# A change to a kernel

A Trainium2 kernel in raw Bass. Each change is traced through the code before it is run; then its result is given, and at the end why.

## The inputs

From the reference program:

~~~python
D_MODEL = 1024
BATCH = 1
SEQ = 1024
DEPTH = 1
GRID_W = 64
CTX_LEN = 256
N_FOURIER_GROUPS = 4
FOURIER_GROUP_W = 128
FOURIER_W = N_FOURIER_GROUPS * FOURIER_GROUP_W
N_HEADS = 8
QK_NOPE = 64
QK_ROPE = 32
HEAD_QK = QK_NOPE + QK_ROPE
V_DIM = 64
Q_LORA = 256
KV_LORA = 128
MLA_W = N_HEADS * V_DIM
N_BRANCH = 2
D_FF = 4 * D_MODEL
D_IN = FOURIER_W + Q_LORA + KV_LORA + QK_ROPE + N_BRANCH * D_MODEL
ROPE_THETA = 10000.0
Q_BLOCK = 128
EPS = 1e-6
DEPTH_2 = 2
N_MEM = 256
D_MAIN = D_MODEL
N_POOL_GROUPS = 4
POOL_WINDOWS = (2, 4, 8, 16)
POOL_GROUP = D_MAIN // N_POOL_GROUPS
FOX_HEADS = 16
FOX_HEAD_DIM = D_MAIN // FOX_HEADS
MEM_HEADS = 4
MEM_HEAD_DIM = 128
D_MEM = MEM_HEADS * MEM_HEAD_DIM
D_MIX = D_MAIN + D_MEM
D_IN_2 = 2 * D_MIX
N_A = DEPTH_2 // 2
N_B = DEPTH_2 - N_A
ALPHA = (2 * DEPTH_2) ** 0.25
BETA = (8 * DEPTH_2) ** -0.25
LN_EPS = 1e-5
_drawn_inputs = setup_inputs
def setup_inputs(seed=0):
    out = dict(first_inputs(seed))
    for name, value in second_inputs(seed + 1).items():
        if name != "x":
            out[name + "_2"] = value
    return out
def setup_inputs(seed=0):
    import zlib
    import numpy as np
    out = dict(_drawn_inputs(seed))
    spreads = {}
    factors = {'ctx': 8.0,
     'c_ctx': 6.529,
     'norm1_g': 7.826,
     'b_gate': 8.0,
     'q_norm_g': 8.0,
     'w_qb': 3.868,
     'kv_norm_g': 8.0,
     'q_gain': 8.0,
     'k_gain': 8.0,
     'mem_2': 3.037,
     'w_mem_kv_2': 2.868,
     'pool_scale_2': 3.3}
    for name, (base, spread) in spreads.items():
        noise = np.random.default_rng([zlib.crc32(name.encode()), seed]).standard_normal(out[name].shape)
        drawn = base * np.exp(spread * noise) if base else spread * noise
        out[name] = __import__('jax').numpy.asarray(drawn.astype(out[name].dtype))
    for name, factor in factors.items():
        out[name] = (out[name] * factor).astype(out[name].dtype)
    return out
~~~

## The kernel

This version passes the check below. Parts that the changes do not touch are left out, as marked.

~~~python
import math
from contextlib import ExitStack
import concourse.bass as bass
import numpy as np
from concourse import mybir
ALU = mybir.AluOpType
ACT = mybir.ActivationFunctionType
AXX = mybir.AxisListType.X
F = mybir.dt.float32
R = mybir.dt.float32r
P = 128
T = 1024
CTX = 256
KEYS = T + CTX
D = 1024
KT = D // P
HALF = 512
PW = 1024
NH, NOPE, ROPE, VD = 8, 64, 32, 64
# ... lines 20 to 24 left out
FOX = 16
# ... lines 26 to 63 left out
def projections(h):
    i = h // 2
    if h == FOX - 1:
# ... lines 67 to 133 left out
def build(nc, d, out, upto=99, dbg=None):
    ctx = ExitStack()
    with ctx:
# ... lines 137 to 155 left out
        rs = sb("rs", [P, KEYS])
        rs0 = nc.sbuf_base - 4 * KEYS
# ... lines 158 to 161 left out
        krate, krows = small("krate", 40, [P, NH, 10]), small("krows", 120, [P, P])
        acc = sb("acc", [P, KEYS])
        accr = nc.alloc_sbuf_tensor_at("accr", [P, T], R, offset=nc.sbuf_base - 4 * KEYS)
        tmp, mrow, tmpr = [], [], []
        for i in range(2):
            tmp.append(sb(f"tmp{i}", [P, KEYS]))
            tmpr.append(nc.alloc_sbuf_tensor_at(f"tmpr{i}", [P, T], R, offset=nc.sbuf_base - 4 * KEYS))
            mrow.append(nc.alloc_sbuf_tensor_at(f"mrow{i}", [P, P], R, offset=nc.sbuf_base - 4 * CTX))
# ... lines 170 to 179 left out
        Mhi, Mlo = at("Mhi", 0, [P, KT, CTX], R), at("Mlo", 8, [P, KT, CTX], R)
        Mraw = at("Mraw", 16, [P, KT, CTX])
        Mw = [[at(f"Mw{i}{n}", (24, 32, 56)[i] + 4 * n, [P, PW], R) for n in range(2)] for i in range(3)]
        mks = [at("mks_hi", 40, [P, MH, CTX], R), at("mks_lo", 44, [P, MH, CTX], R)]
        mvs = [at("mvs_hi", 48, [P, 2, HALF], R), at("mvs_lo", 52, [P, 2, HALF], R)]
        XT = at("XT", 64, [P, KT, T])
        CT = at("CT", 96, [P, KT, CTX])
        HChi, HClo = at("HChi", 104, [P, KT, CTX], R), at("HClo", 112, [P, KT, CTX], R)
        adaE = [at(f"adaE{i}", (0, 16, 104, 138)[i], [P, 2, KT, 256]) for i in range(4)]
        adas = [at(f"adas{i}", 122 + 8 * i, [P, KT, 256]) for i in range(2)]
        erow = [rs[0:2, HALF * b:HALF * b + HALF] for b in range(2)]
        acc2 = at("acc2", 138, [P, 4096])
        ql, kvl, kr = at("ql", 64, [P, 2, T]), at("kvl", 72, [P, KEYS]), at("kr", 77, [P, KEYS])
        Fhi, Flo = at("Fhi", 90, [P, KT, FW], R), at("Flo", 106, [P, KT, FW], R)
        qnhi, qnlo = at("qnhi", 122, [P, 2, T], R), at("qnlo", 130, [P, 2, T], R)
        kvhi, kvlo = at("kvhi", 138, [P, KEYS], R), at("kvlo", 143, [P, KEYS], R)
# ... lines 196 to 199 left out
        krs = [at("kr_hi", 64, [P, KEYS], R), at("kr_lo", 69, [P, KEYS], R)]
        stg = [[at(f"stg{j}{n}", (64, 74)[j] + 4 * n, [P, T], R) for n in range(2)] for j in range(2)]
        vst = [at(f"vst{j}", (64, 74)[j], [P, NH, 2, P], R) for j in range(2)]
# ... lines 203 to 211 left out
        Ea = [[at(f"Ea{j}{n}", 64 + 20 * j + 10 * n, [P, 10, CTX], R) for n in range(2)] for j in range(2)]
        Va = [at(f"Va{j}", 104 + 5 * j, [P, 10, P], R) for j in range(2)]
        keyB = [(acc[:, 0:T], acc[:, T:KEYS]), (rs[:, 0:T], at("keyB1", 158, [P, CTX])[:, :])]
        qrate = at("qrate", 159, [P, KT, NH])
        o32 = [at(f"o32{j}", 114 + 4 * j, [P, T]) for j in range(2)]
        At = [at("At_hi", 0, [P, NG, T], R), at("At_lo", 16, [P, NG, T], R)]
        sg = [[rs[:, 0:T], acc[:, 0:T]], [at(f"sg{j}", 64 + 4 * j, [P, T])[:, :] for j in range(2)]]
# ... lines 219 to 224 left out
        pu = [rs[:, 0:T + 16], acc[:, 0:T + 16]]
# ... lines 226 to 230 left out
        Km = [[at(f"Km{j}{n}", 44 - 4 * j + n, [P, CTX], R) for n in range(2)] for j in range(2)]
# ... lines 232 to 237 left out
        SGm = rs[:, 0:T]
        maskc = tmp[1][:, KEYS - P:KEYS]
# ... lines 240 to 244 left out
        ET = [[at("ETa_hi", 36, [P, 6, CTX], R), at("ETa_lo", 42, [P, 6, CTX], R)],
              [at("ETb_hi", 80, [P, KT, CTX], R), at("ETb_lo", 88, [P, KT, CTX], R)]]
        other = tmp[0][:, T:KEYS]
        SG = (rs, acc)
# ... lines 249 to 255 left out
        ps = ctx.enter_context(nc.psum_tensor("ps", [P, 8 * HALF], F))
# ... lines 257 to 259 left out
        mk_d = scratch("mk_d", 2, 2, P, MH, CTX)
# ... lines 261 to 263 left out
        kn_d, kr_d = scratch("kn_d", 2, 4, P, KEYS), scratch("kr_d", 2, ROPE, KEYS)
        rate_d = scratch("rate_d", NH, KEYS)
        v_d = scratch("v_d", P, NH, 10, P)
        cum_d = scratch("cum_d", FOX, T)
# ... lines 268 to 270 left out
        def S(name):
            if name not in sems:
                sems[name] = ctx.enter_context(nc.semaphore(name))
            return sems[name]
# ... lines 275 to 279 left out
            if isinstance(i, int):
                t, i = t + tiles * i, 0
            n = T0[stage] + t
            eng.wait_ge(g_free[n % 2], n // 2 + 1 + (tiles // 2) * i + PRIMED["g_free"])
        def pair_of(stage, t):
            n = T0[stage] + t
            return G[n % 2], g_free[n % 2]
        def panels_done(eng, stage, per, i, j):
            eng.wait_ge(S("panel_done"), P0[stage] + per * i + j + 1)
        def pair(pe, stage, tiles, i, t):
            if isinstance(i, int):
                t, i = t + tiles * i, 0
            n = T0[stage] + t
            pe.wait_ge(g_free[n % 2], n // 2 + (tiles // 2) * i + PRIMED["g_free"])
            return G[n % 2]
        def whi_of(w, k):
            return w[:, k * HALF:(k + 1) * HALF]
        def wout_weights(kind, x):
            return (whi[x % 2], wlo[x % 2]) if kind == "w" else Mw[x % 3]
        def dft_weights(n):
            return (whi[n // 2 % 2], wlo[n // 2 % 2]) if WAVES[n] == "C" else Sw[n // 2 % 2]
        def pm_buf(g, t):
            return pa[1]
        def pool_count(g, t, s):
            return g * (g + 1) + t * (g + 1) + s + 1
        PRIMED = {"mk_stored": 1, "mv_stored": 1, "y_lo": 1, "n2_acc": 1, "g_free": 1}
        PV = ps[:, 4 * HALF:6 * HALF]
        def mm3(o, wh, wl, xh, xl, start, stop):
            nc.tensor.matmul(o, wh, xh, start=start, stop=False)
            nc.tensor.matmul(o, wh, xl, start=False, stop=False)
            return nc.tensor.matmul(o, wl, xh, start=False, stop=stop)
        def others(r0):
            return slice(64 - r0, 128 - r0)
        SLOTS = 8 * NH
        LAST_QUERIES = (slice(0, 768), slice(768, T))
        def keys_of(g):
# ... lines 316 to 321 stand in the diff
            return ORDER.index(stage) <= upto
        def sp_program(sp):
            def load_panel(stage, per, i, j):
                if isinstance(i, int):
                    j, i = j + per * i, 0
                n = P0[stage] + LEAD + j
                q = n + per * i
                sp.wait_ge(S("split"), q - 1)
                for to, of in placed(raw[n % 2], q) if isinstance(i, int) else [(raw[n % 2][:, :], d["w"][q + STREAM_GAP])]:
                    sp.dma_start(to, of).then_inc(S(f"loaded{n % 2}"), 16)
            def stream(q):
                if q < P0["gates"]:
                    return 16 + q
                if q >= P0["mlp"]:
                    return STREAM_GAP + q
                if q < P0["wout"]:
                    return 16 + STREAM_GAP + q
                kind, t = WOUT[q - P0["wout"]]
                return t if kind == "m" else 16 + STREAM_GAP + P0["wout"] + t
            def placed(buf, q):
                if P0["dft"] <= q < P0["merge"]:
                    n = q - P0["dft"]
                    return [(buf[:, :], d["w"][DFT_AT + n // 2 + (4 if WAVES[n] == "S" else 0)])]
                if P0["merge"] <= q < P0["wout"]:
                    t = q - P0["merge"]
                    return [(buf[:, 0:HALF], wf_d[t].rearrange("p b c -> p (b c)")),
                            (buf[:, HALF:PW], d["w"][16 + STREAM_GAP + q][:, HALF:PW])]
                p0 = P0["gates"]
                if q < p0:
                    return [(buf[:, :], d["w"][stream(q)])]
                g0 = 16 + p0
                if q < P0["dft"]:
                    heads = d["w"][g0:g0 + 32:4].rearrange("h p c -> p h c")
                    if q == p0 + 2:
                        return [(buf[:, HALF * k:HALF * k + HALF].rearrange("p (h c) -> p h c", c=NOPE), heads[:, :, QK * k:QK * k + NOPE]) for k in range(2)]
                    if q == p0 + 3:
# ... lines 358 to 384 left out
                h = [kq_panel(h) for h in range(FOX)].index(m)
# ... lines 386 to 421 left out
            if on("gates"):
# ... lines 423 to 437 left out
                def store_prep(n):
# ... lines 439 to 445 left out
                    for m in range(2):
                        if kind == "kctx":
                            sp.dma_start(kn_d[m].rearrange("i p c -> p i c")[:, :, T:KEYS], f32(stg[j][m][:, :]).rearrange("p (i c) -> p i c", c=CTX)).then_inc(done, 16)
# ... lines 449 to 464 left out
                for t in range(16):
# ... lines 466 to 489 left out
                    if t == 13:
                        sp.wait_ge(S("rates"), 9)
                        sp.dma_start(rate_d.rearrange("h (t p) -> (h t) p", p=P), krows[0:NH * 10, :]).then_inc(S("rate_stored"), 16)
            if on("mla"):
# ... lines 494 to 501 left out
                def head_rates(h):
                    for b, c in zip(keyB[h % 2], (slice(0, T), slice(T, KEYS))):
# ... lines 504 to 536 left out
            if on("mla"):
                for h in range(NH - 2):
# ... lines 539 to 542 left out
                    sp.wait_ge(S("ml_out"), 12 * (h + 1) - 2)
                    head_v(h + 2)
            if on("merge"):
                sp.wait_ge(S("gate_stored"), 16 * 16)
                for t in range(8):
                    if t == 0:
                        sp.wait_ge(S("ml_x"), maxima_ahead(SLOTS))
                    if t == 1:
                        sp.wait_ge(S("ml_out"), 12 * NH - 2)
# ... lines 552 to 612 left out
            if on("forget"):
# ... lines 614 to 621 left out
                sp.dma_start(cum_d, ncum[0:FOX, :]).then_inc(S("cum_stored"), 16)
# ... lines 623 to 627 left out
            if on("fox"):
# ... lines 629 to 641 left out
                for h in range(FOX):
                    if h + 1 < FOX:
# ... lines 644 to 646 left out
                    elif h + 1 < FOX:
                        load_panel("fox", 25, 0, gate_panel(h // 2 + 1))
                    if h + 1 < FOX:
# ... lines 650 to 653 left out
                sp.wait_ge(S("fx_out"), 3 * (4 * (FOX - 1) + 2) + 1)
# ... lines 655 to 666 left out
        def pool_program(gp):
            def twice(n):
                two = [P0["gates"] + 2, P0["gates"] + 3] + list(range(P0["merge"], P0["wout"])) + [P0["fox"] + kq_panel(h) for h in range(FOX)]
# ... lines 670 to 756 left out
        def pe_program(pe):
# ... lines 758 to 836 left out
            square_columns(KT, KEYS // P)
            for _ in lat0:
                pass
            norm_rows("n1c", rlat[:, KT:KEYS // P], 2, 6)
            if on("lat"):
                for t in range(1, 4):
# ... lines 843 to 845 left out
                    else:
# ... lines 847 to 850 left out
                        o = ps[:, (2 + t) * HALF:(2 + t) * HALF + CTX]
                        done(blocks(o, wh, wl, HChi, HClo, range(KT), True, True, w=CTX))
# ... lines 853 to 868 left out
            if on("gates"):
# ... lines 870 to 884 left out
                def latent_sums():
# ... lines 886 to 888 left out
                    for t in range(KEYS // P):
                        last = nc.tensor.matmul(ps[:, 5 * HALF + t:5 * HALF + t + 1], tmp[1][:, t * P:t * P + P], onesf[:, 0:1], start=True, stop=True)
                        if t == KEYS // P - 1:
# ... lines 892 to 896 left out
                    for t in range(KEYS // P):
                        last = nc.tensor.matmul(ps[:, c0 + 18 + t:c0 + 19 + t], tmp[0][NOPE:QK, t * P:t * P + P], onesf[NOPE:QK, 0:1], start=True, stop=True)
                        if t == KEYS // P - 1:
# ... lines 900 to 916 left out
                def head_tile(n):
# ... lines 918 to 928 left out
                    for c in range(2):
# ... lines 930 to 939 left out
                        elif kind == "kctx":
                            for i in range(2):
                                w = slice(P * (2 * c + i), P * (2 * c + i) + P)
                                last = mm3(o[:, CTX * i:CTX * i + CTX], KV[0][:, w], KV[1][:, w], kvhi[:, T:KEYS], kvlo[:, T:KEYS], True, True)
# ... lines 944 to 947 left out
                def square_sums(n):
# ... lines 949 to 953 left out
                    for c in range(4 if kind == "kctx" else 2):
                        if kind == "kctx":
                            row, o, cs = 16 + 2 * c, ps[0:HEAD_ROWS, 6 * HALF:6 * HALF + CTX], slice(CTX * c, CTX * c + CTX)
# ... lines 957 to 970 left out
                norm_rows("latkv", rlat, KEYS // P, 4)
# ... lines 972 to 974 left out
                for n in range(len(PREP)):
                    if n == 13:
                        pe.wait_ge(S("rates"), 7)
                        nc.tensor.transpose(ps[0:NH * 10, 6 * HALF:6 * HALF + P], krate[:, :, :].rearrange("p h t -> p (h t)"), ident[:, :]).then_inc(S("rates"), 1)
# ... lines 979 to 1036 left out
            if on("mla"):
                pe.wait_ge(S("consts"), 32)
                def scores(t):
# ... lines 1040 to 1047 left out
                    for c0, c1, o in ((0, HALF, 2 * (t % 2)), (HALF, T, 2 * (t % 2) + 1), (T, KEYS, 4)):
# ... lines 1049 to 1052 left out
                        if c0 == T and t:
                            pe.wait_ge(S("ml_x"), context_read(t - 1))
                            if t >= 4:
                                pe.wait_ge(S("ml_out"), 3 * ((t - 4) // 2) + 3)
# ... lines 1057 to 1068 left out
                def values(u):
# ... lines 1070 to 1073 left out
                    pe.wait_ge(S("ml_x"), context_read(min(2 * u + 3, SLOTS - 1)))
                    o = ps[:, 4 * HALF + CTX:5 * HALF]
# ... lines 1076 to 1078 left out
                    last.then_inc(S("ml_out"), 1)
# ... lines 1080 to 1087 left out
                for t in range(SLOTS):
# ... lines 1089 to 1095 left out
                flips(SLOTS - 1)
                inverse_rows(NH - 1, SLOTS, 0)
                values(4 * NH - 1)
            if on("merge"):
# ... lines 1100 to 1125 left out
                pe.wait_ge(S("ml_x"), maxima_ahead(SLOTS))
                attention_part(0, range(3))
                pe.wait_ge(S("ml_inv"), 3 * NH + 1)
# ... lines 1129 to 1133 left out
            if on("wout"):
# ... lines 1135 to 1137 left out
                def memory_keys(j, l, hd):
# ... lines 1139 to 1142 left out
                    done(blocks(ps[:, b:b + CTX], wh, wl, Mhi, Mlo, range(KT), True, True, w=CTX))
# ... lines 1144 to 1210 left out
            def mem_tiles(l):
                st = f"mem{l + 1}"
                for t in range(7):
                    wh, wl = panel(st, 7, 0, t)
                    o = pair(pe, st, 7, 0, t)
                    if t == 0:
                        for x in range(2):
                            if l and x == 0:
                                pe.wait_ge(S("fx_x"), CHUNKS * FOX - 2)
                            elif l:
                                pe.wait_ge(S("fx_inv"), 3 * FOX)
# ... lines 1222 to 1234 left out
            def mem_heads(l, tiles, begun):
# ... lines 1236 to 1244 left out
                def scores(u):
# ... lines 1246 to 1251 left out
                    for q in range(2):
                        c = slice(P * (2 * p + q), P * (2 * p + q) + P)
                        last = mm3(ps[:, 4 * HALF + CTX * q:4 * HALF + CTX * q + CTX], Qm[h % 2][0][:, c], Qm[h % 2][1][:, c],
                                   Km[h % 2][0][:, :], Km[h % 2][1][:, :], True, True)
                    last.then_inc(S("mem_s"), 1)
                def flips(u):
# ... lines 1258 to 1260 left out
                    for kt in range(2):
                        for q in range(2):
                            c = 6 * HALF + CTX * kt + P * q
                            last = nc.tensor.transpose(ps[:, c:c + P], Em[u % 2][:, q, P * kt:P * kt + P], ident[:, :])
                    last.then_inc(S("mem_t"), 1)
                def values(u):
# ... lines 1267 to 1270 left out
                    o = ps[:, 7 * HALF + CTX * (u % 2):7 * HALF + CTX * (u % 2) + CTX]
# ... lines 1272 to 1292 left out
            def out_proj(l):
# ... lines 1294 to 1349 left out
                for n, (b, col_) in enumerate(((6, mean), (4, var))):
                    pe.wait_ge(S("ln_col"), 4 * l + (1, 4)[n])
                    for t in range(KT):
                        c = b * HALF + P * t
                        last = nc.tensor.matmul(ps[:, c:c + P], col_[:, t:t + 1].to_broadcast([P, P]), ident[:, :], start=True, stop=True)
# ... lines 1355 to 1388 left out
            if on("fox"):
                def half_free(m, s):
# ... lines 1391 to 1397 left out
                    h = [kq_panel(h) for h in range(FOX)].index(m - 1)
# ... lines 1399 to 1452 left out
                def values(h, p):
# ... lines 1454 to 1456 left out
                    if p == 0:
                        pe.wait_ge(S(f"head_v{h % 2}"), 8 * NH + 16 * (h // 2) + 16)
                    if h or p:
                        pe.wait_ge(S("fx_out"), 3 * (4 * h + p))
                    for kt in range(n + 1):
                        c0 = P if kt == n else 0
                        for x in range(2):
                            last = nc.tensor.matmul(ps[:, 5 * HALF + c0:5 * HALF + CTX], Vx[h % 2][:, kt, :], E[x][:, kt, c0:CTX],
# ... lines 1465 to 1479 left out
                for h in range(FOX):
                    steps = half_tiles(h)
                    share = FILL if h < FOX - 2 else FILL_LAST
# ... lines 1483 to 1493 left out
                    if h == FOX - 1:
# ... lines 1495 to 1498 left out
                    if h == FOX - 1:
# ... lines 1500 to 1545 left out
        def act_program(act):
            def copy(dst, src, sem, func=ACT.Copy, **kw):
                nc.scalar.activation(dst, src, func, **kw).then_inc(sem, 1)
# ... lines 1549 to 1566 left out
            def context_squares(a):
                for k in (a, a + 1):
                    if k >= 2:
                        act.wait_ge(S("sq_acc"), 8 + k - 1)
                    copy(tmp[k % 2][:, T:KEYS], CT[:, k, :], S("sq"), ACT.Square)
# ... lines 1572 to 1582 left out
            root(act, "n1c", rlat[:, KT:KEYS // P])
            apply_act(act, "n1c", KT, CTX, lambda k: HChi[:, k, :], lambda k: scc[:, k:k + 1], lambda k: modc[:, k:k + 1], c0=T)
            if on("lat"):
                for t in range(4):
# ... lines 1587 to 1590 left out
                    else:
                        r, dst = ((slice(0, P), kvl), (slice(64, QK), kr))[t - 2]
                        copy(dst[r, 0:T], g[r, :], free)
                        copy(dst[r, T:KEYS], ps[r, (2 + t) * HALF:(2 + t) * HALF + CTX], S("lat_ctx"))
# ... lines 1595 to 1612 left out
            if on("gates"):
# ... lines 1614 to 1665 left out
                for n in range(len(PREP)):
# ... lines 1667 to 1678 left out
                    if n == 13:
                        act.wait_ge(S("rates"), 8)
                        copy(krows[0:NH * 10, :], ps[0:NH * 10, 6 * HALF:6 * HALF + P], S("rates"))
                    head_tile(n)
                for t in range(tiles_by(len(PREP) - 1), 16):
                    gate(t)
            if on("dft"):
                for t in range(KT):
                    act.wait_ge(S("dft_s"), t + 1)
                    copy(Phi[:, t, :], ps[:, P_BANK[t] * HALF:(P_BANK[t] + 1) * HALF], S("dft_hi"))
                act.wait_ge(S("wf_moved"), STAGED + 64)
                copy(W64[0:96, :], w64, S("dft_hi"))
                panels_done(act, "dft", 8, 0, 6)
                for b in range(2):
                    copy(Y1[0][:, b, :], ps[:, (4 + b) * HALF:(5 + b) * HALF], S("dft_hi"))
                copy(row, ps[0:1, 7 * HALF:8 * HALF], S("dft_hi"))
                act.wait_ge(S("dft_lo"), made_low("ze"))
                for r in (0, 32):
                    copy(E64[r:r + 4, 0:HALF], ps[0:4, 6 * HALF:7 * HALF], S("dft_hi"))
                panels_done(act, "dft", 8, 0, 7)
                for b in range(2):
                    copy(Y2[0][:, b, :], ps[:, (2 + b) * HALF:(3 + b) * HALF], S("dft_hi"))
                act.wait_ge(S("dft_s"), 9)
                copy(Y1c[:, :, 0:1], ps[:, 7 * HALF:7 * HALF + 2].rearrange("p (b x) -> p b x", x=1), S("dft_hi"))
                for r in (0, 32):
                    copy(E64[r:r + 4, HALF:HALF + 1], ps[0:4, 7 * HALF + 2:7 * HALF + 3], S("dft_hi"))
            if on("mla"):
                act.wait_ge(S("wf_moved"), STAGED + 96)
                act.wait_ge(S("consts"), 32)
                copy(identr[:, :], ident[:, :], S("identr"))
                copy(onesr[:, :], onesf[:, :], S("identr"))
                def flip_hi(t):
                    u = t // 2
                    if u >= 2:
                        act.wait_ge(S("ml_out"), 3 * (u - 2) + 1)
                    for g in range(3):
                        k = keys_of(g)
                        act.wait_ge(S("ml_t"), 3 * t + g + 1)
                        copy(Ea[u % 2][0][:, k[0]:k[-1] + 1, P * (t % 2):P * (t % 2) + P],
# ... lines 1718 to 1729 stand in the diff
                    copy(At[0][:, i, :], o32[i % 2][:, :], S("ml_at"))
                def last_pair_hi():
                    for n, c in enumerate(LAST_QUERIES):
                        act.wait_ge(S("ml_inv"), 3 * NH + n)
                        copy(At[0][:, 3, c], o32[1][:, c], S("ml_at"))
                for t in range(SLOTS):
                    if t:
                        flip_hi(t - 1)
                    exps(t)
                    if t >= 3 and t % 2:
                        other_half((t - 3) // 2)
                    if t >= 16 and t % 16 == 4:
                        pair_hi(t // 16 - 1)
                flip_hi(SLOTS - 1)
                other_half(4 * NH - 1)
                last_pair_hi()
            if on("merge"):
                act.wait_ge(S("ml_at"), 10)
                for t in range(9):
                    if t < 8:
                        act.wait_ge(S("dft_s"), t + 10)
                        if t >= 2:
                            act.wait_ge(S("y_full"), t - 1)
                        copy(p2c[t % 2][:, :], pair_of("merge", 2 * t)[0][:, HALF:T], S("dft_hi"))
                    if t:
                        act.wait_ge(S("y_full"), t)
                        copy(Yhi[:, t - 1, :], mmA[1 - t % 2][:, :], S("y_hi"))
            if on("wout"):
                def memory_keys(l, hd):
                    panels_done(act, "wout", 24, 0, WOUT.index(("m", 8 * l + hd)))
                    if hd == 0:
                        act.wait_ge(S("mk_stored"), 32 * l + PRIMED["mk_stored"])
                    b = (6 + hd % 2) * HALF
                    copy(mks[0][:, hd, :], ps[:, b:b + CTX], S("mk_hi"))
                def memory_values(l):
                    panels_done(act, "wout", 24, 0, WOUT.index(("m", 8 * l + 7)))
# ... lines 1766 to 1826 left out
            def mem_heads(l):
# ... lines 1828 to 1831 left out
                def exps(u):
# ... lines 1833 to 1836 left out
                    for q in range(2):
                        x = 8 * (h % 2) + 2 * p + q
                        copy(Em[u % 2][:, q, :], ps[:, 4 * HALF + CTX * q:4 * HALF + CTX * q + CTX], S("mem_exp"), ACT.Exp, scale=SCALE["mem"],
# ... lines 1840 to 1887 left out
            def out_proj(l):
# ... lines 1889 to 1892 left out
                copy(rs[:, 0:T], ps[:, 4 * HALF:6 * HALF], S("ln_sh"), scale=1.0 / P)
# ... lines 1894 to 1911 left out
                if l == 0:
# ... lines 1913 to 1915 left out
                    copy(rs[:, 0:T], ps[:, 4 * HALF:6 * HALF], S("ln_sh"))
# ... lines 1917 to 1927 left out
            if on("forget"):
                r = slice(0, FOX)
# ... lines 1930 to 1948 left out
            if on("fox"):
# ... lines 1950 to 1969 left out
                    else:
                        act.wait_ge(S("cum"), 1)
                        if x >= 2:
                            act.wait_ge(S("fx_yg"), x - 1)
                        copy(SG[x % 2][:, c], g, S("fx_sig"), ACT.Tanh, scale=0.5)
                def exps(h, qt):
                    x = 8 * (h % 2) + qt
                    act.wait_ge(S("fx_x"), CHUNKS * h + first_chunk(qt) + chunks_of(qt))
                    e = tmp[qt % 2][:, 0:P * qt + P]
                    copy(e, e, S("fx_e"), ACT.Exp, scale=-1.0, bias=neg_max[:, x:x + 1], accum_out=row_sum[:, x:x + 1])
                def flip_hi(h, qt):
                    p = qt // 2
                    if 4 * h + p >= 2:
                        act.wait_ge(S("fx_out"), 3 * (4 * h + p) - 5)
                    for x in range(chunks_of(qt)):
                        n = CHUNKS * h + first_chunk(qt) + x
                        k0, k1 = 4 * x, min(4 * x + 4, qt + 1)
                        act.wait_ge(S("fx_t"), n + 1)
                        b = (3 + n % 2) * HALF
                        copy(ET[p % 2][0][:, k0:k1, P * (qt % 2):P * (qt % 2) + P], ps[:, b:b + P * (k1 - k0)].rearrange("p (k q) -> p k q", q=P), S("fx_hi"))
                def other_half(h, p):
                    o = others(64 * (h % 2))
                    r = slice(64 * (h % 2), 64 * (h % 2) + 64)
                    act.wait_ge(S("fx_out"), 3 * (4 * h + p) + 1)
                    copy(other[r, :], ps[o, 5 * HALF:5 * HALF + CTX], S("fx_out"))
                for x in (("kq", 0, 0), ("kq", 0, 1), ("gate", 0, 0), ("gate", 0, 1)):
                    project(*x)
                for h in range(FOX):
                    before = projections(h - 1)[2:] if h else []
                    mine = projections(h)[0:2]
                    for qt in range(8):
                        if qt:
                            flip_hi(h, qt - 1)
                        exps(h, qt)
                        if qt in (3, 5, 7):
                            other_half(h, qt // 2 - 1)
# ... lines 2006 to 2012 stand in the diff
            if on("mem2"):
                mem_heads(1)
            if on("out2"):
                out_proj(1)
        def dve_program(dve):
            def sub(lo, x, hi, sem):
                nc.vector.tensor_tensor(lo, x, f32(hi), ALU.subtract).then_inc(sem, 1)
            def tt(o, a, b, op, sem):
                nc.vector.tensor_tensor(o, a, b, op).then_inc(sem, 1)
            nc.vector.memset(onesf[:, :], 1.0).then_inc(S("memsets"), 1)
            c = 0
            for name, places in PRIMED.items():
                for sem in ([S(name)] if name != "g_free" else [S(f"{name}{b}") for b in range(2)]):
                    for _ in range(places):
                        nc.vector.memset(primes[:, c:c + 1], 0.0).then_inc(sem, 1)
                        c += 1
            dve.wait_ge(S("silu"), 1)
            pairs = lambda x: x.rearrange("p (x k) -> p k x", x=2)
            tt(silc[:, :].rearrange("p (k x) -> p k x", x=2), pairs(cols[:, 0:16]), pairs(sigc[:, :]), ALU.mult, S("silu"))
            dve.wait_ge(S("silu"), 2)
            def ada(c, dst, sil0, sem, wait_self):
                for k in range(KT):
                    o = dst
                    w_ = adas[c % 2][:, k, :]
                    s_ = silc[:, 2 * k + sil0:2 * k + sil0 + 1]
                    if k == 0:
                        ins = nc.vector.tensor_scalar(o, w_, s_, None, ALU.mult)
                    else:
                        dve.wait_ge(S("ada_link"), wait_self(k))
                        ins = nc.vector.scalar_tensor_tensor(o, w_, s_, o, ALU.mult, ALU.add)
                    ins.then_inc(S("ada_link") if k < KT - 1 else S(sem), 1)
            dve.wait_ge(S("x_loaded"), 16)
            for k in range(KT):
                dve.wait_ge(S("sq"), k + 1)
                if k == 0:
                    nc.vector.tensor_copy(acc[:, 0:T], tmp[0][:, 0:T]).then_inc(S("sq_acc"), 1)
# ... lines 2049 to 2051 left out
            def context_squares(a):
                for k in (a, a + 1):
                    dve.wait_ge(S("sq"), 8 + k + 1)
                    if k == 0:
                        nc.vector.tensor_copy(acc[:, T:KEYS], tmp[0][:, T:KEYS]).then_inc(S("sq_acc"), 1)
                    else:
                        dve.wait_ge(S("sq_acc"), 8 + k)
                        tt(acc[:, T:KEYS], acc[:, T:KEYS], tmp[k % 2][:, T:KEYS], ALU.add, S("sq_acc"))
# ... lines 2060 to 2082 left out
            mean_square(dve, "n1c", rlat[:, KT:KEYS // P], ps[:, m6 + KT:m6 + KEYS // P], D)
            dve.wait_ge(S("norm_rows"), 2)
            apply_dve(dve, "n1c", KT, lambda k: CT[:, k, :], CTX, lambda k: HClo[:, k, :], lambda k: HChi[:, k, :], ps[:, 6 * HALF:6 * HALF + CTX], c0=T)
            if on("f"):
# ... lines 2087 to 2117 left out
                tt(kvl[:, :], kvl[:, :], ps[:, 4 * HALF:4 * HALF + KEYS], ALU.mult, S("lat_rows_read"))
# ... lines 2119 to 2137 left out
            if on("gates"):
# ... lines 2139 to 2164 left out
                def rates():
# ... lines 2166 to 2168 left out
                    tt(qrate[:, :, :], sums[:, :, 0:NH], lat_ms[:, :, :].to_broadcast([P, KT, NH]), ALU.add, S("rates"))
                    for a, b, c in ((0, KT, NH), (KT, 10, 2 * NH)):
                        nc.vector.scalar_tensor_tensor(krate[:, :, a:b], sums[:, 0:b - a, c:c + NH].rearrange("p t h -> p h t"), 1.0 / QK,
                                                       kr_ms[:, :, a:b].to_broadcast([P, NH, b - a]), ALU.mult, ALU.add).then_inc(S("rates"), 1)
# ... lines 2173 to 2193 left out
                        nc.vector.memset(f32(E64[0:96, :]), 0.0).then_inc(S("dft_lo"), 1)
                dve.wait_ge(S("dft_hi"), made_high("w64"))
                sub(W64[32:64, :], tmp[0][32:64, 0:T], W64[32:64, :], S("dft_lo"))
                dve.wait_ge(S("dft_lo"), made_low("m2"))
                flat = lambda x: x[:, :, :, :].rearrange("p t b c -> p (t b c)")
                dve.wait_ge(S("wf_moved"), STAGED + 64)
                nc.vector.scalar_tensor_tensor(flat(Wm), flat(Wa), keep, flat(Wb), ALU.mult, ALU.subtract).then_inc(S("dft_lo"), 1)
                dve.wait_ge(S("dft_lo"), made_low("wm"))
                tt(flat(Wa), flat(Wa), flat(Wb), ALU.add, S("dft_lo"))
                for b in range(2):
                    dve.wait_ge(S("dft_hi"), made_high(f"y1{b}"))
                    sub(Y1[1][:, b, :], ps[:, (4 + b) * HALF:(5 + b) * HALF], Y1[0][:, b, :], S("dft_lo"))
                dve.wait_ge(S("dft_hi"), made_high("e1"))
                sub(E64[64:68, 0:HALF], ps[0:4, 6 * HALF:7 * HALF], E64[0:4, 0:HALF], S("dft_lo"))
                for b in range(2):
                    dve.wait_ge(S("dft_hi"), made_high(f"y2{b}"))
                    sub(Y2[1][:, b, :], ps[:, (2 + b) * HALF:(3 + b) * HALF], Y2[0][:, b, :], S("dft_lo"))
                dve.wait_ge(S("dft_hi"), made_high("ce1"))
                sub(Y1c[:, :, 1:2], ps[:, 7 * HALF:7 * HALF + 2].rearrange("p (b x) -> p b x", x=1), Y1c[:, :, 0:1], S("dft_lo"))
                sub(E64[64:68, HALF:HALF + 1], ps[0:4, 7 * HALF + 2:7 * HALF + 3], E64[0:4, HALF:HALF + 1], S("dft_lo"))
            if on("mla"):
                def row_max(t):
                    h, qt = t // 8, t % 8
                    col_ = neg_max[:, 8 * (h % 2) + qt:8 * (h % 2) + qt + 1]
                    x0 = maxima_ahead(t)
                    parts = ((T, KEYS, 4, 3), (0, T, 2, 2)) if t % 2 else ((0, HALF, 0, 1), (HALF, T, 1, 2), (T, KEYS, 4, 3))
                    if t >= 2:
                        dve.wait_ge(S("ml_t"), 3 * (t - 1))
                    if qt == 0:
                        dve.wait_ge(S(f"ml_qk{h % 2}"), 128 * (h // 2) + 160)
                    top = mx[:, 16 + qt:17 + qt]
                    for n, (c0, c1, o, made) in enumerate(parts):
                        dve.wait_ge(S("ml_s"), 3 * t + made)
                        if n:
                            dve.wait_ge(S("ml_x"), x0 + n)
                        rate = keyB[h % 2][1] if c0 == T else keyB[h % 2][0][:, c0:c1]
# ... lines 2230 to 2236 stand in the diff
                        k = keys_of(g)
                        c = slice(P * (t % 2), P * (t % 2) + P)
                        dve.wait_ge(S("ml_hi"), 3 * t + g + 1)
                        sub(Ea[u % 2][1][:, k[0]:k[-1] + 1, c], ps[:, (5 + g) * HALF:(5 + g) * HALF + P * len(k)].rearrange("p (k q) -> p k q", q=P),
                            Ea[u % 2][0][:, k[0]:k[-1] + 1, c], S("ml_lo"))
# ... lines 2242 to 2249 stand in the diff
                    nc.vector.reciprocal(inv_sum[:, x], row_sum[:, x]).then_inc(S("ml_inv"), 1)
# ... lines 2251 to 2257 stand in the diff
                    dve.wait_ge(S("ml_at"), 2 * i + 1)
                    sub(At[1][:, i, :], o32[i % 2][:, :], At[0][:, i, :], S("ml_at"))
                def last_product(n):
                    c = LAST_QUERIES[n]
# ... lines 2262 to 2268 stand in the diff
                        dve.wait_ge(S("ml_at"), 8)
# ... lines 2270 to 2285 stand in the diff
                add(4 * NH - 1)
                last_product(1)
                last_pair_lo()
            if on("merge"):
                def fourier_part(t):
                    f, free = pair_of("merge", 2 * t)
                    m, c = mmA[t % 2], 7 * HALF + 2 * t
                    dve.wait_ge(S("dft_s"), t + 10)
                    nc.vector.tensor_reduce(m[:, HALF:HALF + 1], ps[:, c:c + 2], AXX, ALU.add).then_inc(S("dft_lo"), 1)
                    dve.wait_ge(S("dft_hi"), made_high(f"f{t}"))
                    tt(m[:, 0:HALF], f[:, 0:HALF], p2c[t % 2][:, :], ALU.add, S("dft_lo"))
                    tt(m[:, T - 1:HALF:-1], f[:, 1:HALF], p2c[t % 2][:, 1:HALF], ALU.subtract, free)
                def low_part(t):
                    dve.wait_ge(S("y_hi"), t + 1)
                    sub(Ylo[:, t, :], mmA[t % 2][:, :], Yhi[:, t, :], S("y_lo"))
                for t in range(8):
                    m = mmA[t % 2]
                    fourier_part(t)
                    if t:
                        low_part(t - 1)
                    dve.wait_ge(S(f"sg_loaded{t % 2}"), 32 * (t // 2) + 32)
                    evicted(dve, "merge", 16, 0, 2 * t)
                    dve.wait_ge(S("dft_lo"), made_low(f"s{t}"))
                    tt(m[:, :], m[:, :], sg[t % 2][0], ALU.mult, S("dft_lo"))
                    panels_done(dve, "merge", 8, 0, t)
                    g, free = pair_of("merge", 2 * t + 1)
                    if t:
                        dve.wait_ge(S("y_full"), t)
                    tt(mm2[:, :], g, sg[t % 2][1], ALU.mult, free)
                    evicted(dve, "merge", 16, 0, 2 * t + 1)
                    dve.wait_ge(S("dft_lo"), made_low(f"g{t}"))
                    tt(m[:, :], m[:, :], mm2[:, :], ALU.add, S("y_full"))
                low_part(7)
            if on("wout"):
                def memory_keys(l, hd):
                    dve.wait_ge(S("mk_hi"), 4 * l + hd + 1)
                    b = (6 + hd % 2) * HALF
                    sub(mks[1][:, hd, :], ps[:, b:b + CTX], mks[0][:, hd, :], S("mk_lo"))
# ... lines 2324 to 2427 left out
            def mem_heads(l):
                st = f"mem{l + 1}"
                n0, h0 = PAIRS * l, 8 * l
                def row_max(u):
                    h, p = divmod(u, 4)
                    x = 8 * (h % 2) + 2 * p
                    top = mx[:, 16 + 2 * (u % 2):18 + 2 * (u % 2)]
                    dve.wait_ge(S("mem_s"), n0 + u + 1)
                    nc.vector.reduce_max(top, ps[:, 4 * HALF:5 * HALF].rearrange("p (q k) -> p q k", q=2), AXX).then_inc(S("mem_max"), 1)
                    dve.wait_ge(S("mem_max"), 2 * (n0 + u) + 1)
                    nc.vector.tensor_scalar(neg_max[:, x:x + 2], top, -SCALE["mem"], None, ALU.mult).then_inc(S("mem_max"), 1)
# ... lines 2439 to 2486 left out
            def out_proj(l):
                st = f"out{l + 1}"
                nc.vector.memset(ln_eps, LN_EPS).then_inc(S("memsets"), 1)
                s_row = rs[:, 0:T]
# ... lines 2491 to 2571 left out
                def scaled(k):
# ... lines 2573 to 2575 left out
                    tt(tmp[k % 2][:, 0:T] if l == 0 else Z[:, k, :], Z[:, k, :], rs[:, 0:T] if l == 0 else ps[:, 4 * HALF:6 * HALF], ALU.mult, S("ap_t"))
# ... lines 2577 to 2601 left out
            if on("forget"):
                r = slice(0, FOX)
# ... lines 2604 to 2614 left out
                nc.vector.memset(rs[r, 0:T], 1.0).then_inc(S("gate_log"), 1)
# ... lines 2616 to 2620 left out
                nc.vector.tensor_tensor_scan(ncum[r, :], rs[r, 0:T], acc[r, 0:T], 0.0, ALU.mult, ALU.add).then_inc(S("cum"), 1)
                token_values(1)
            if on("fox"):
# ... lines 2624 to 2641 left out
                def row_max(h, qt, x):
                    col_ = neg_max[:, 8 * (h % 2) + qt:8 * (h % 2) + qt + 1]
# ... lines 2644 to 2650 left out
                        dve.wait_ge(S("fx_x"), n)
                    c0, c1 = HALF * x, min(HALF * x + HALF, (qt + 1) * P)
                    b = (n % 3) * HALF
                    nc.vector.tensor_tensor_reduce(tmp[qt % 2][:, c0:c1], ps[:, b:b + c1 - c0], ncB[:, c0:c1], -1.0, col_ if x else 3e38, ALU.add,
                                                   ALU.min, col_).then_inc(S("fx_x"), 1)
                def flip_lo(h, qt, x):
                    p = qt // 2
                    n = CHUNKS * h + first_chunk(qt) + x
                    k0, k1 = 4 * x, min(4 * x + 4, qt + 1)
                    dve.wait_ge(S("fx_hi"), n + 1)
                    b = (3 + n % 2) * HALF
                    c = slice(P * (qt % 2), P * (qt % 2) + P)
                    sub(ET[p % 2][1][:, k0:k1, c], ps[:, b:b + P * (k1 - k0)].rearrange("p (k q) -> p k q", q=P), ET[p % 2][0][:, k0:k1, c], S("fx_lo"))
                def add(h, p):
                    r = slice(64 * (h % 2), 64 * (h % 2) + 64)
                    dve.wait_ge(S("fx_out"), 3 * (4 * h + p) + 2)
                    if h == 0 and p == 0:
                        dve.wait_ge(S("fx_vst"), 32)
                    tt(Y32[r, h // 2, CTX * p:CTX * p + CTX], ps[r, 5 * HALF:5 * HALF + CTX], other[r, :], ALU.add, S("fx_out"))
                def gate(i):
                    dve.wait_ge(S("fx_inv"), 3 * (2 * i + 2))
                    dve.wait_ge(S("fx_g"), 2 * i + 2)
                    nc.vector.scalar_tensor_tensor(Y32[:, i, :], Y32[:, i, :], 0.5, SG[i % 2][:, 0:T], ALU.mult, ALU.mult).then_inc(S("fx_yg"), 1)
                for x in (("kq", 0, 0), ("kq", 0, 1), ("gate", 0, 0), ("gate", 0, 1)):
                    project(*x)
                for h in range(FOX):
                    r = slice(64 * (h % 2), 64 * (h % 2) + 64)
                    before = projections(h - 1)[2:] if h else []
                    mine = projections(h)[0:2]
                    for qt in range(8):
                        for x in range(chunks_of(qt)):
                            row_max(h, qt, x)
                        for x in range(chunks_of(qt - 1) if qt else 0):
                            flip_lo(h, qt - 1, x)
                        if qt in (3, 5, 7):
                            add(h, qt // 2 - 1)
# ... lines 2687 to 2695 stand in the diff
                    nc.vector.reciprocal(inv_sum[:, x], row_sum[:, x]).then_inc(S("fx_inv"), 1)
                    for x in range(2):
                        flip_lo(h, 7, x)
                    add(h, 3)
                    dve.wait_ge(S("fx_inv"), 3 * h + 2)
                    dve.wait_ge(S("fx_out"), 3 * (4 * h + 4))
                    tt(Y32[r, h // 2, :], Y32[r, h // 2, :], ps[r, HALF:HALF + T], ALU.mult, S("fx_inv"))
                gate(7)
            if on("mem2"):
                mem_heads(1)
            if on("out2"):
                out_proj(1)
        @block.sync
        def _(sp):
            sp_program(sp)
        @block.gpsimd
        def _(gp):
            pool_program(gp)
        @block.tensor
        def _(pe):
            pe_program(pe)
        @block.scalar
        def _(act):
            act_program(act)
        @block.vector
        def _(dve):
            dve_program(dve)
def _tiles(w):
    k, n = w.shape
    return w.reshape(k // P, P, n // P, P).transpose(2, 1, 0, 3).reshape(n // P, P, k)
def _moving(w):
    k, n = w.shape
    return w.reshape(k // 256, 2, P, n).transpose(0, 2, 1, 3).reshape(k // 256, P, 2 * n)
def _padded(a):
    return np.pad(a, ((0, 0), (0, 0), (0, PW - a.shape[2])))
def _feature_major(x):
    n = x.shape[0]
    return np.ascontiguousarray(x.T.reshape(KT, P, n).transpose(1, 0, 2))
def _stream(i):
# ... lines 2735 to 2740 left out
    for h in range(NH):
        q = qb[:, QK * h:QK * h + QK].reshape(2, P, QK).transpose(1, 0, 2).reshape(1, P, 2 * QK)
        parts += [_padded(q), gates[2 * h:2 * h + 1], _padded(kvb[None, :, P * h:P * h + P]), gates[2 * h + 1:2 * h + 2]]
    parts.append(_padded(kvb.reshape(P, NH, P)[:, :, NOPE:].reshape(1, P, FW)))
# ... lines 2745 to 2764 left out
    fg = np.pad(w_kv2[:, 2 * D:], ((0, 0), (0, P - FOX)))
# ... lines 2766 to 2780 left out
def _rope():
# ... lines 2782 to 2786 left out
    cos, sin = np.ones((QK, KEYS), np.float32), np.zeros((QK, KEYS), np.float32)
# ... lines 2788 to 2816 left out
~~~

## The check

Each version is built for the chip and then run in the instruction-level simulator with its race detector on. The run must end, and the outputs must be finite and agree with the reference within bounds. A version can fail by a data race, a semaphore race, a deadlock, NaN or inf, wrong values, a read of memory that it has not written, or a refusal by the build. The simulator fills memory that was never written with NaN and refuses most reads of bytes that still belong to an earlier tile.

## Change 1, to the kernel above

~~~diff
--- before.py
+++ after.py
@@ -316,6 +316,10 @@
             return range(4 * g, min(4 * g + 4, 10))
         def context_read(t):
             return maxima_ahead(t) + (1 if t % 2 else 3)
+        def sums_ahead(t):
+            return max(0, (t + 1) // 2 - 2)
+        def summed(u):
+            return 3 * u + 6 if 2 * u + 4 < SLOTS else SLOTS + u + 1
         def maxima_ahead(t):
             return 5 * (t // 2) + 3 * (t % 2)
         def on(stage):
@@ -1718,12 +1722,15 @@
                              ps[:, (5 + g) * HALF:(5 + g) * HALF + P * len(k)].rearrange("p (k q) -> p k q", q=P), S("ml_hi"))
                 def exps(t):
                     x = 8 * (t // 8 % 2) + t % 8
-                    act.wait_ge(S("ml_max"), t + 1)
+                    act.wait_ge(S("ml_made"), t + 1 + sums_ahead(t))
                     copy(tmp[t % 2][:, :], tmp[t % 2][:, :], S("ml_e"), ACT.Exp, bias=neg_max[:, x:x + 1], accum_out=row_sum[:, x:x + 1])
                 def other_half(u):
                     h = u // 4
                     r = slice(64 * (h % 2), 64 * (h % 2) + 64)
                     act.wait_ge(S("ml_out"), 3 * u + 1)
+                    copy(o32[h // 2 % 2][r, CTX * (u % 4):CTX * (u % 4) + CTX], ps[r, 4 * HALF + CTX:5 * HALF], S("ml_out"))
+                    if u == 4 * NH - 1:
+                        act.wait_ge(S("ml_made"), summed(u - 1))
                     copy(rs[r, T:KEYS], ps[others(64 * (h % 2)), 4 * HALF + CTX:5 * HALF], S("ml_out"))
                 def pair_hi(i):
                     act.wait_ge(S("ml_inv"), 6 * i + 6)
@@ -2006,7 +2013,7 @@
                         if qt == 0:
                             for x in before:
                                 project(*x)
-                        if qt in (2, 4 if h < FOX - 2 else 5) and mine:
+                        if qt in (2, 5) and mine:
                             project(*mine[qt // 4])
                     flip_hi(h, 7)
                     other_half(h, 3)
@@ -2230,7 +2237,7 @@
                         nc.vector.tensor_tensor_reduce(tmp[t % 2][:, c0:c1], ps[:, o * HALF:o * HALF + c1 - c0], rate, qrate[:, qt, h:h + 1],
                                                        top if n else -3e38, ALU.mult, ALU.max, top).then_inc(S("ml_x"), 1)
                     dve.wait_ge(S("ml_x"), x0 + len(parts))
-                    nc.vector.tensor_scalar(col_, top, -1.0, None, ALU.mult).then_inc(S("ml_max"), 1)
+                    nc.vector.tensor_scalar(col_, top, -1.0, None, ALU.mult).then_inc(S("ml_made"), 1)
                 def flip_lo(t):
                     u = t // 2
                     for g in range(3):
@@ -2242,8 +2249,9 @@
                 def add(u):
                     h, p = u // 4, u % 4
                     r = slice(64 * (h % 2), 64 * (h % 2) + 64)
-                    dve.wait_ge(S("ml_out"), 3 * u + 2)
-                    tt(o32[h // 2 % 2][r, CTX * p:CTX * p + CTX], ps[r, 4 * HALF + CTX:5 * HALF], rs[r, T:KEYS], ALU.add, S("ml_out"))
+                    dve.wait_ge(S("ml_out"), 3 * u + 3)
+                    o = o32[h // 2 % 2][r, CTX * p:CTX * p + CTX]
+                    tt(o, o, rs[r, T:KEYS], ALU.add, S("ml_made"))
                 def inverse(h):
                     x = slice(8 * (h % 2), 8 * (h % 2) + 8)
                     dve.wait_ge(S("ml_e"), 8 * h + 8)
@@ -2251,7 +2259,7 @@
                 def product(h, b):
                     r = slice(64 * (h % 2), 64 * (h % 2) + 64)
                     dve.wait_ge(S("ml_inv"), 3 * h + 2)
-                    dve.wait_ge(S("ml_out"), 12 * h + 12)
+                    dve.wait_ge(S("ml_made"), summed(4 * h + 3))
                     o = o32[h // 2 % 2][r, :]
                     tt(o, o, ps[r, b * HALF:b * HALF + T], ALU.mult, S("ml_inv"))
                 def pair_lo(i):
@@ -2262,7 +2270,7 @@
                     r = slice(64, 128)
                     if n == 0:
                         dve.wait_ge(S("ml_inv"), 3 * NH - 1)
-                    dve.wait_ge(S("ml_out"), 12 * NH - 3 + 3 * n)
+                    dve.wait_ge(S("ml_made"), summed(4 * NH - 2 + n))
                     tt(o32[1][r, c], o32[1][r, c], ps[r, c], ALU.mult, S("ml_inv"))
                 def last_pair_lo():
                     for n, c in enumerate(LAST_QUERIES):
@@ -2270,16 +2278,17 @@
                         sub(At[1][:, 3, c], o32[1][:, c], At[0][:, 3, c], S("ml_at"))
                 for t in range(SLOTS):
                     row_max(t)
+                    if t >= 4 and t % 2 == 0:
+                        add(t // 2 - 2)
                     if t >= 8 and t % 8 == 3:
                         product(t // 8 - 1, 0)
                     if t:
                         flip_lo(t - 1)
-                    if t >= 3 and t % 2:
-                        add((t - 3) // 2)
                     if t >= 8 and t % 8 == 1:
                         inverse(t // 8 - 1)
                     if t >= 16 and t % 16 == 4:
                         pair_lo(t // 16 - 1)
+                add(4 * NH - 2)
                 inverse(NH - 1)
                 flip_lo(SLOTS - 1)
                 last_product(0)
@@ -2687,9 +2696,9 @@
                         if qt == 0:
                             for x in before:
                                 project(*x)
-                        if qt in (2, 4 if h < FOX - 2 else 5) and mine:
+                        if qt in (2, 5) and mine:
                             project(*mine[qt // 4])
-                        if qt == 3 and h % 2 == 0 and h:
+                        if qt == 1 and h % 2 == 0 and h:
                             gate(h // 2 - 1)
                     x = slice(8 * (h % 2), 8 * (h % 2) + 8)
                     dve.wait_ge(S("fx_e"), 8 * h + 8)
~~~

### Trace

1. Hunks in order.
- `sums_ahead` and `summed` are new helpers that count increments of `ml_made`.
- ACT `exps` waits on `ml_made` instead of `ml_max`.
- ACT `other_half` gains a copy from PSUM bank 4 into `o32`, and a wait before the `rs` copy for u = 31.
- ACT fox projections move from qt 4 to 5 for h < 14.
- DVE `row_max` increments `ml_made`.
- DVE `add` reads `o32` and `rs`, waits for `ml_out` 3u+3 and increments `ml_made`.
- `product` and `last_product` wait on `ml_made`.
- The `add` calls move: even t from 4, and one after the loop.
- DVE fox projections move like ACT's, and the fox `gate` moves from qt 3 to qt 1.

2. Does `ml_made` count what `exps` assumes? All its printed increments are on DVE. Per slot these are `row_max(t)`, then `add(t // 2 - 2)` for even t from 4.
- t = 3: the maximum takes it to 4, and the wait is 4+0.
- t = 4: the maximum gives 5, `sums_ahead(4)` = 0, wait 5. `add(0)` then gives 6.
- t = 5: the maximum gives 7, and the wait is 6+1.
- t = 36: adds 0 to 15 came before, so 37+16 = 53, with `sums_ahead` = 18-2 = 16.
- t = 63: 64 plus adds 0 to 29 is 94, with `sums_ahead` = 30.

Every value matches its own maximum.

3. Does `summed(u)` name the right add? Add 0 lands on 6 = 3*0+6. Add 15, at t = 34, lands on 35+16 = 51 = 3*15+6. Add 29, at t = 62, lands on 63+30 = 93 = 3*29+6. For u = 30, 2u+4 is 64, so the other branch gives 64+31 = 95, which is the add after the loop. For u = 31 it gives 96, the last add.

4. `ml_out` still takes three increments per u. PE gives 3u+1 and the two ACT copies give 3u+2 and 3u+3. PE's wait `3 * ((t - 4) // 2) + 3` before context scores used to cover one ACT copy and DVE's add. It now covers both ACT copies, which are the only printed readers of that half bank. The printed SP waits `12 * (h + 1) - 2` and `12 * NH - 2` still fall on PE's increment of the head's last u. `flip_hi`'s 3(u-2)+1 is also PE's.

5. Can bank 4 be touched by two engines at once? `values(u)` waits for `context_read(2u+3)`. For odd t the context part comes first in `row_max`, so this is that DVE read. ACT's copies follow `ml_out` 3u+1. The next context scores, t = 2u+4, wait for 3u+3, and `row_max(2u+4)` can read that bank only after those scores. The ACT reads therefore sit between DVE's two reads. The Trainium skill's PSUM page counts two readers on one bank and quadrant as a collision, so this ordering matters, and it holds. At u = 31 nothing follows the last context read.

6. Can `rs[r, T:KEYS]` be overwritten before the add reads it? The add no longer increments `ml_out`, so the old protection has gone. `other_half(u+1)` runs after `exps(2u+5)`, which waits for 2u+6+(u+1) and so includes `add(u)`. For u = 0, `exps(5)` waits for 7, past `add(0)` at 6. At t = 63, `other_half(30)` follows a count of 94, past `add(29)` at 93. No `exps` comes between u = 30 and u = 31, and there the new `act.wait_ge(S("ml_made"), summed(u - 1))` waits for 95. That line closes the tail.

7. `o32` now has ACT as first writer. `add(u)` waits for 3u+3, so both copies have landed before it reads. Slot reuse: heads 0 and 1 use `o32[0]`, and `pair_hi(0)` and `pair_lo(0)` read it at t = 20. ACT next writes it at u = 16, t = 35, after `exps(35)` has waited for a maximum that DVE issued much later. `pair_hi` is earlier on ACT itself, and `pair_lo` waits for its `ml_at` increment, so an order after `pair_lo` covers that read too. For `o32[1]` the low part reads at t = 36 and the rewrite is at u = 24, t = 51. Vector's queue is strict FIFO, so those late counts cover the low-part reads. Within a pair the two heads use different 64 partitions.

8. `product(h, 0)` at t = 8h+11 waits for `summed(4h+3)` = 12h+15, made by the add at t = 8h+10. The semaphore then stands at 12h+16 after `row_max`, so it passes. `last_product(0)` covers columns 0 to 767 and waits for 95. ACT's u = 31 copy writes columns 768 to 1023, so it is disjoint. `last_product(1)` waits for 96.

9. Is there a cycle? `add(u)` at t = 2u+4 needs 3u+3, but `row_max(2u+4)` already needed context scores that waited for the same value, so it cannot block the queue ahead of `flip_lo(2u+3)`. At the tail, `add(30)` needs 93 from ACT at t = 63. That needs `values(30)`, which needs `flip_lo(61)` (done at t = 62) and `row_max(63)`. `flip_lo(63)` comes later, and only `values(31)` needs it. ACT's wait for 95 needs that add alone. No cycle among the printed lines.

10. Legality: ACT reads PSUM and writes fp32 SBUF on the same partitions. The add has two SBUF inputs, both starting at partition 0 or both at 64, the same quadrant. The output is one of the inputs, address for address. Whether a left-out line still waits on `ml_max` cannot be seen.

11. Fox projections: both consumers move together to qt 5, so the order of tiles is unchanged and only the release of the second half is later. Could PE need that release before it issues the scores of qt 5 or `values(h, 1)`? Only a later half tile in the same bank would ask for it. `half_tiles`, `FILL` and the body of `half_free` are left out, so this cannot be settled. The last two heads already ran with 5, under another share.

12. Fox `gate(h // 2 - 1)` at qt 1 waits for `fx_inv` 3h. The last of those is head h-1's final `tt` on DVE, already issued. `fx_g` h is the gate projection of that pair. Projections run at qt 0, 2 and 5, so moving from 3 to 1 skips only the qt 2 projection, a `mine` entry. The start block projects kq halves first and then gate, and `gate_panel(h // 2 + 1)` is loaded a pair ahead, so pair h/2-1 is older. An earlier `fx_yg` only relaxes ACT's `Tanh` wait.

13. The riskiest new access is ACT's write of `rs` at u = 31 against `add(30)`, closed by the wait for 95. The slot counts, bank 4 order and `o32` reuse all hold. What remains is a possible hang from the later fox release, resting on lines left out. The forecast is that the version passes.

Verdict before the run: it passes the check (chance of passing: 80 in 100).

### Result

The version passed the check. It also gave the right result on a Trainium2 chip.

## Why change 1 passed

A near version failed with a data race:

~~~text
RaceCondition: Single-core race (core 0)
WRITE(rs) without proper synchronization with prior op READ(rs) which is DVE instruction #921, but this WRITE is only synchronized with DVE instructions through #920.
Prior Instruction I-22627 : DVE TensorTensor wait:S[ml_out]>=93 out=[dt.float32@o321_148_set+66048:[[1024, 64], [1, 256]]] in=[dt.float32@o321_148_set+66048:[[1024, 64], [1, 256]], dt.float32@rs_set+82944:[[1280, 64], [1, 256]]] op=AluOpType.add  update:S[ml_made]++1
Current Instruction I-19004 : ACT Activation out=[dt.float32@rs_set+82944:[[1280, 64], [1, 256]]] in=[dt.float32@ps_set+2304:[[4096, 64], [1, 256]], 0, 1, 0] func=ActivationFunctionType.Copy  update:S[ml_out]++1
~~~

From that version to this one:

~~~diff
--- before.py
+++ after.py
@@ -1730,4 +1730,6 @@
                     act.wait_ge(S("ml_out"), 3 * u + 1)
                     copy(o32[h // 2 % 2][r, CTX * (u % 4):CTX * (u % 4) + CTX], ps[r, 4 * HALF + CTX:5 * HALF], S("ml_out"))
+                    if u == 4 * NH - 1:
+                        act.wait_ge(S("ml_made"), summed(u - 1))
                     copy(rs[r, T:KEYS], ps[others(64 * (h % 2)), 4 * HALF + CTX:5 * HALF], S("ml_out"))
                 def pair_hi(i):
@@ -2287,7 +2289,7 @@
                     if t >= 16 and t % 16 == 4:
                         pair_lo(t // 16 - 1)
+                add(4 * NH - 2)
                 inverse(NH - 1)
                 flip_lo(SLOTS - 1)
-                add(4 * NH - 2)
                 last_product(0)
                 add(4 * NH - 1)
~~~

The weakest place is the last use of `rs[r, T:KEYS]`. `add(u)` no longer increments `ml_out`, so ACT's next write of that buffer needs another proof that the read is over. Up to u = 30, `exps` supplies it: `exps(63)` waits for 94, past the 93 of `add(29)`. No `exps` runs between `other_half(30)` and `other_half(31)`.

In the near version `add(4 * NH - 2)` stood after `flip_lo(SLOTS - 1)`, and the last `rs` copy followed only `ml_out` 94. The message shows the gap. DVE #921 reads `rs`, waits for `ml_out` 93 = 3*30+3 and updates `ml_made`. The ACT write is ordered with DVE only through #920, likely the last `flip_lo` subtraction, reached through PE's values.

Here `act.wait_ge(S("ml_made"), summed(u - 1))` waits for 95, the count only `add(30)` brings. The add also moved ahead of `flip_lo(63)`, which likely puts it inside the order PE passes on, though those waits are left out. Either edit alone was not run.

The rule comes from the message: a write must be synchronised with the prior read of the same bytes. Before change 1, `add` incremented `ml_out` itself, and later waits on that semaphore carried the order. The chip run was also right.

The trace in hindsight. Step 6 decided it: `other_half(30)` follows 94, nothing on `ml_made` follows it before u = 31, and the new wait for 95 = 64+31 covers `add(30)`. It credits the wait alone; the add's move ahead of `flip_lo(63)` is the other edit made since the near version. Steps 2, 3 and 8 recount correctly: 53, 94, 51, 95, 96 and 12h+15.

Step 11 rested on left-out lines (`half_tiles`, `FILL`, `half_free`), and step 12 partly on the unprinted order of projections. Step 10 left open a stray wait on `ml_max`. The pass settles in the simulator that none of these hangs or races, and the chip run gave the right result.

To carry over. When a reader's increment moves to another semaphore, check every later overwrite of its buffer for a wait that still covers that read, above all after the loop, where the per-slot waits have stopped.
